# A change to a kernel

A Trainium2 kernel in Tile. Each change is traced through the code before it is run; then its result is given, and at the end why.

## The inputs

From the reference program:

~~~python
D_MODEL = 1024
BATCH = 1
SEQ = 1024
DEPTH = 1
DEC_BATCH = 1
DEC_SEQ = 64
PAST_LEN = 512
CHUNK = 64
Q_BLOCK = 128
NORM_EPS = 1e-6
SSM_D_INNER = 2 * D_MODEL
SSM_HEAD_DIM = 64
SSM_HEADS = SSM_D_INNER // SSM_HEAD_DIM
SSM_GROUPS = 4
SSM_HEADS_PER_GROUP = SSM_HEADS // SSM_GROUPS
SSM_D_STATE = 128
SSM_CONV = 4
SSM_CONV_DIM = SSM_D_INNER + 2 * SSM_GROUPS * SSM_D_STATE
DT_MIN = 1e-3
DT_MAX = 1e-1
ATT_HEADS = 8
ATT_HEAD_DIM = 64
ATT_QK_WIDTH = 2 * ATT_HEADS * ATT_HEAD_DIM
ATT_V_WIDTH = ATT_HEADS * 2 * ATT_HEAD_DIM
ROPE_THETA = 500000.0
ROT_DIM = ATT_HEAD_DIM // 4
D_FF = 2816
FFN_CONV = 3
IN_SIZES = (SSM_D_INNER, SSM_CONV_DIM, SSM_HEADS, ATT_QK_WIDTH, ATT_QK_WIDTH, ATT_V_WIDTH, D_MODEL, D_MODEL)
IN_WIDTH = sum(IN_SIZES)
kernel_name = "hybrid_ssd_diffattn_convffn_stream_step"
~~~

The reference program's inputs, by name, type and shape:

~~~text
x_prompt: float32 [1, 1024, 1024]
x_sample: float32 [1, 64, 1024]
cache_k: float32 [1, 1, 512, 16, 64]
cache_v: float32 [1, 1, 512, 8, 128]
state_ssm: float32 [1, 1, 32, 64, 128]
state_ssm_conv: float32 [1, 1, 3, 3072]
state_ffn_conv: float32 [1, 1, 2, 2816]
norm_mix_w: float32 [1, 1024]
w_in: float32 [1, 1024, 10272]
ssm_conv_w: float32 [1, 4, 3072]
ssm_conv_b: float32 [1, 3072]
ssm_dt_bias: float32 [1, 32]
ssm_a_log: float32 [1, 32]
ssm_d: float32 [1, 32]
ssm_norm_w: float32 [1, 2048]
q_norm_w: float32 [1, 64]
k_norm_w: float32 [1, 64]
lambda_q1: float32 [1, 64]
lambda_k1: float32 [1, 64]
lambda_q2: float32 [1, 64]
lambda_k2: float32 [1, 64]
subln_w: float32 [1, 128]
w_branch_ssm: float32 [1, 2048, 1024]
w_branch_attn: float32 [1, 1024, 1024]
w_out: float32 [1, 1024, 1024]
norm_ffn_w: float32 [1, 1024]
w_up: float32 [1, 1024, 5632]
ffn_conv_w: float32 [1, 3, 2816]
ffn_conv_b: float32 [1, 2816]
w_down: float32 [1, 2816, 1024]
~~~

## The kernel

This version passes the check below. Parts that the changes do not touch are left out, as marked.

~~~python
import math
from itertools import chain
from contextlib import ExitStack
import concourse.bass as bass
import concourse.tile as tile
from concourse import mybir
from concourse._compat import with_exitstack
F32 = mybir.dt.float32
R32 = mybir.dt.float32r
AF = mybir.ActivationFunctionType
ALU = mybir.AluOpType
AX = mybir.AxisListType
PSUM = bass.MemoryType.PSUM
DRAM = bass.MemoryType.DRAM
P = 128
D = 1024
KT = D // P
TP, TS = 1024, 64
T = TP + TS
PAST = 512
WIDE = ((0, 384), (384, 384), (768, 320))
HT = T // 2
# ... lines 23 to 33 left out
ORD = (0, 1, 5, 2, 3, 4, 6)
QW = T // 4
ROWS = dict(fa=4, fb=4, fu=4, fs=2, fp=3, fh=2)
PARTS = ("b11", "t2", "b21", "t3", "t1", "t4", "b22")
FPADW = 2 + TP + 2 + TS
# ... lines 39 to 51 left out
DEEP = 2
PROBS = 5
RAW = 6
IN_ROWS = dict(fs=2, fu=2, fp=4, fc=3, fx=2, ss=2)
ZS = 3
AHEAD_IN = 100
AHEAD = 100
ZR = 3
# ... lines 60 to 66 stand in the diff
         + [("z", i) for i in range(ZS)] + [x for i in range(ZS) for x in (*(("c", 4 * i + j) for j in range(4)), ("z", ZS + i))])
O_MIX, O_FFN, O_CW, O_CB, O_SN, O_D = 0, 8, 16, 112, 136, 152
O_QN, O_KN, O_FW, O_FB, O_CS = 168, 176, 184, 250, 272
O_FS, O_DTB, O_AL, O_SUB, O_LAM = 344, 388, 420, 452, 580
N_PRM = 836
@with_exitstack
def hybrid_layer(ctx: ExitStack, tc: tile.TileContext, xT, xt, prm, cst, rope, wvd, win, wbs, wba, wout, wup, wdn,
                 ckT, cv, st0, yT, kT, v, ssm, conv, ffn):
    nc = tc.nc
    V, S, G, PE = nc.vector, nc.scalar, nc.gpsimd, nc.tensor
    act = S.activation
    load = nc.sync.dma_start
    dram = ctx.enter_context(tc.tile_pool(name="dram", bufs=1, space=DRAM))
    cp = ctx.enter_context(tc.tile_pool(name="cp", bufs=1))
    def scratch(name, shape, dt=F32):
        return dram.tile(shape, dt, name=name, tag=name)
    q_st, k_st = (scratch(n, [2 * D, T]) for n in ("q_st", "k_st"))
    q_r, k_r = (scratch(n, [D, T]) for n in ("q_r", "k_r"))
    c_st = scratch("c_st", [2 * D, PAST])
    p_sc = {n: scratch(f"p_{n}", [4 * P, HT]) for n in ("t3", "t1", "t4", "b22", "b12")}
    m_sc, n_sc = scratch("m_sc", [D, T]), scratch("n_sc", [D, T])
    x_sc = scratch("x_sc", [3 * D, T])
    o_sc, y_sc = scratch("o_sc", [2 * D, T]), scratch("y_sc", [3 * D, T])
    z_sc, g_sc = scratch("z_sc", [2 * D, T]), scratch("g_sc", [2 * D, T])
    a_sc = scratch("a_sc", [9, 32, P])
    r_sc = scratch("r_sc", [9, P])
    h_sc = scratch("h_sc", [DFF, T])
    t_sc = scratch("t_sc", [DFF, T])
    par = cp.tile([P, N_PRM], F32, name="par")
    con = cp.tile([P, 4 * P], F32, name="con")
    ident, ones, tri, blk = (con[:, i * P : (i + 1) * P] for i in range(4))
    eps_t = cp.tile([P, 1], F32, name="eps_t")
    V.memset(eps_t, EPS)
    def col(o):
        return par[:, o : o + 1]
    pm = ctx.enter_context(tc.tile_pool(name="pm", bufs=2, space=PSUM))
    more, at_bank = (None, 0), 0
    def acc(w):
        nonlocal at_bank
        pool, n = more
        at_bank = (at_bank + 1) % (n + 2)
        pool, tag = (pool, "mx") if at_bank < n else (pm, "mm")
        t = pool.tile([P, 512], F32, name=tag, tag=tag)
        return t[:, :w]
    wp = tc.alloc_tile_pool(name="wp", bufs=1, side="right")
    extra, turn, ahead, quick = None, 0, AHEAD_IN, QUICK
    def weight_tiles(k, m, pool=None):
        nonlocal turn
# ... lines 115 to 117 left out
        w = p.tile([P, WMAX], F32, name="w_f", tag="w_f", bufs=b)
        hi = p.tile([P, WMAX], R32, name="w_hi", tag="w_hi", bufs=b)
# ... lines 120 to 128 left out
    def product(ps, terms):
        n = len(terms)
        for i, (a_hi, a_lo, b_hi, b_lo) in enumerate(terms):
            PE.matmul(ps, a_hi, b_hi, start=i == 0, stop=False)
            PE.matmul(ps, a_hi, b_lo, start=False, stop=False)
            PE.matmul(ps, a_lo, b_hi, start=False, stop=i == n - 1)
    def product_over(ps, w_hi, w_lo, rows_of):
        product(ps, [(w_hi[:, k], w_lo[:, k], *rows_of[k]) for k in range(KT)])
    def project(block, evac):
        w_hi, w_lo = weights(block, KT, P)
        for (c, w), rows_of in zip(CH, plain):
            ps = acc(w)
# ... lines 141 to 144 left out
    def units_of(name, s, at=None):
# ... lines 146 to 149 left out
    def branch(stage, side, src, wts, gates, adds, out, step=1):
        def next_to(m, c, w):
            tiles = []
            for d, r0 in ([(g_sc, gates)] if gates is not None else []) + [(d, 0) for d in adds]:
                t = side()[:, :w]
                load(out=t, in_=d[r0 + P * m : r0 + P * (m + 1), c : c + w])
                tiles.append(t)
# ... lines 157 to 161 left out
        for i, (c, w) in enumerate(CH):
            tiles = {(f"b{h + 1}{i // 2 + 1}", i % 2): units_of(f"b{h + 1}{i // 2 + 1}", i % 2) for h in range(2)}
            parts.append(k_rows(tiles, i // 2, i % 2))
            for k in range(0, KT, step):
                if stage is None:
                    for u, t in enumerate(tiles[f"b{k // 4 + 1}{i // 2 + 1}", i % 2]):
# ... lines 168 to 175 left out
        for ms in TURNS:
            wt = [weights(wts[m], KT, P) for m in ms]
            for (c, w), rows_of in zip(CH, parts):
                for m, (w_hi, w_lo) in zip(ms, wt):
                    beside = ready.pop((m, c)) if (m, c) in ready else next_to(m, c, w)
                    if gates == 0:
                        seen["tanh"] = act(beside[0], beside[0], AF.Tanh, scale=0.5)
                    to = beside[0] if beside else side()[:, :w]
                    ps = acc(w)
                    product_over(ps, w_hi, w_lo, rows_of)
                    with tc.high_priority(ahead):
                        if not beside:
# ... lines 188 to 190 left out
                        else:
                            V.tensor_tensor(out=beside[1], in0=beside[1], in1=ps, op=ALU.add)
                    if adds:
                        V.scalar_tensor_tensor(to, to, 1.0, beside[1], ALU.add, ALU.mult)
                        V.tensor_tensor(out=to, in0=to, in1=beside[2], op=ALU.add)
# ... lines 196 to 199 left out
    def run(gen):
        for _ in gen:
            pass
    def rstd_of(pool, out, mean, w, tag, scale=1.0, top=384, t=None):
        t = t or [pool.tile([P, top], F32, name=f"{tag}{i}", tag=f"{tag}{i}") for i in range(2)]
        u, r = (x[: out.shape[0], :w] for x in t)
        act(u, mean, AF.Ln, bias=eps_t[: out.shape[0]], scale=scale)
        act(r, u, AF.Exp, scale=-0.5)
        act(u, r, AF.Square, scale=math.sqrt(0.5 * scale))
        V.scalar_tensor_tensor(u, mean, EPS / scale, u, ALU.add, ALU.mult)
        V.scalar_tensor_tensor(out, u, -1.5, r, ALU.add, ALU.mult)
    dq = tc.alloc_tile_pool(name="dq", bufs=1)
    nacum, decs = (dq.tile([P, 9, 32], F32, name=n) for n in ("nacum", "decs"))
    dtt = dq.tile([P, 2, 9, 32], F32, name="dtt")
    dt_tok, dtw = dtt[:, 0], dtt[:, 1]
    conv_o = dq.tile([P, CONV_TILES, 6], F32, name="conv_o")
    xn_pool = tc.alloc_tile_pool(name="xn", bufs=1)
    xn = [[xn_pool.tile([P, KT, w], R32, name=f"xn_{u}{x}", tag=f"{u}{x}") for u in ("hi", "lo")] for x, (c, w) in enumerate(WIDE)]
# ... lines 218 to 220 left out
    ps1 = None
    psv = tc.alloc_tile_pool(name="psv", bufs=6, space=PSUM)
    more = psv, 6
    def stat(w):
        t = ps1.tile([P, 512], F32, name="st", tag="st")
        return t[:, :w]
    nx = tc.alloc_tile_pool(name="nx", bufs=1, side="right")
    st = tc.alloc_tile_pool(name="st", bufs=1, side="right")
# ... lines 229 to 232 left out
    with tc.high_priority(QUICK):
        load(out=par[:, :O_CW], in_=prm[:, :O_CW])
        V.tensor_scalar_mul(par[:, :O_CW], par[:, :O_CW], -1.0)
    load(out=par[:, O_DTB:O_AL], in_=prm[:, O_DTB:O_AL])
    def plain_rows():
        c = 0
        for x, w in enumerate(NORM):
# ... lines 240 to 244 left out
            for k in range(KT):
                hi, lo = (t[:, k, c % 384 : c % 384 + w] for t in xn[c // 384])
                act(hi, xc[:, k, :w], AF.Copy, scale=col(O_MIX + k))
# ... lines 248 to 253 left out
    def token_roots():
        V.memset(rtok, 1.0)
        for a, b in ROOTS:
            for i in range(a, b):
                n = min(P, T - i * P)
# ... lines 259 to 263 left out
    def staged(name):
        return st.tile([P, 384], F32, name=name, tag="zr", bufs=ZR)
    def values(f, w2, dt=None):
        m = 256 if dt is None else 272
        for i in range(9):
            n = min(P, T - i * P)
            ps = acc(m)[:n]
# ... lines 271 to 273 left out
            with tc.high_priority(quick or ahead):
                act(vo[:n], ps[:, :256], AF.Copy, scale=rtok[:n, i : i + 1])
                if dt is not None:
                    V.scalar_tensor_tensor(dt[:n, i, 16 * f : 16 * f + 16], ps[:, 256:], rtok[:n, i : i + 1],
                                           par[:n, O_DTB + 16 * f : O_DTB + 16 * f + 16], ALU.mult, ALU.add)
            load(out=v[P * i : P * i + n, 256 * f : 256 * (f + 1)], in_=vo[:n])
            yield
    V.memset(dtw[TS:, 8], 0.0)
    more_rows, roots = plain_rows(), token_roots()
    w2 = [weight_tiles(4, 272) for u in range(2)]
    with tc.high_priority(QUICK):
        for u, by in enumerate((1, 2)):
            next(more_rows)
            for k in range(0, 4, by):
                load(out=w2[u][0][:, k : k + by], in_=wvd[u].rearrange("p (k m) -> p k m", k=4)[:, k : k + by])
        for u, by in enumerate((1, 2)):
            w, hi, lo = w2[u]
            for k in range(0, 4, by):
                for _ in range(by):
                    next(more_rows)
                S.copy(hi[:, k : k + by], w[:, k : k + by])
                V.tensor_tensor(out=lo[:, k : k + by], in0=w[:, k : k + by], in1=hi[:, k : k + by], op=ALU.subtract)
    next(roots)
    by_k = lambda sets: [[t[:, k] for t in s[-2:]] for s in sets for k in range(4)]
    two = [values(0, by_k(w2), dtw)]
    ahead = QUICK
    next(two[0])
    ahead = AHEAD_IN
    with tc.high_priority(SOON):
        next(more_rows)
    next(roots)
    for _ in range(LEAD):
        next(two[0])
    two.append(values(1, by_k([weights(wvd[2 + u], 4, 272, p) for u, p in enumerate((extra, first))]), dtw))
    next(two[1])
    run(more_rows)
    run(roots)
    for i in range(8):
        for u in two:
            next(u, None)
        if i == 3:
            load(out=con, in_=cst)
            for a, b in ((O_CW, O_DTB), (O_AL, N_PRM)):
                load(out=par[:, a:b], in_=prm[:, a:b])
            for a, b, by in ((O_SN, O_SN + 4 * ZS, -1.0), (O_SN + 4 * ZS, O_D, -0.5), (O_QN, O_FW, -1.0)):
                V.tensor_scalar_mul(par[:, a:b], par[:, a:b], by)
    for u in two:
        run(u)
    quick = None
    psv.release()
    ps1 = s1.enter_context(tc.tile_pool(name="ps1", bufs=1, space=PSUM))
    more = s1.enter_context(tc.tile_pool(name="psx", bufs=5, space=PSUM)), 5
    first.release()
    extra.release()
    st.release()
    nx.release()
    extra = None
    un1 = tc.alloc_tile_pool(name="xq", bufs=1, side="right")
    st = tc.alloc_tile_pool(name="st", bufs=1, side="right")
    raw = tc.alloc_tile_pool(name="raw", bufs=1, side="right")
    un2 = None
    ps = stat(P)
    PE.matmul(ps[:9], rtok, ident, start=True, stop=True)
    S.copy(rt, ps[:9])
    load(out=r_sc, in_=rt)
    load(out=rrow, in_=r_sc.rearrange("a b -> (a b)")[:T].unsqueeze(0).to_broadcast([P, T]))
    w2 = [weights(win[B_V + u], 4, 256) for u in range(2)]
    third = values(2, by_k(w2))
# ... lines 342 to 344 left out
        w = wp.tile([P, WMAX], F32, name="w_f", tag="w_f", bufs=2)[:, :1024]
# ... lines 346 to 351 left out
    fourth = values(3, w3)
# ... lines 353 to 355 left out
        V.tensor_tensor(out=lo, in0=src, in1=hi, op=ALU.subtract)
# ... lines 357 to 361 left out
    for s in range(2):
        parts["t2", s] = units_of("t2", s, "b12")
    def raw_row(name):
        return raw.tile([P, T], F32, name=name, tag="raw", bufs=RAW)
    def rooted(k):
        x = [raw_row("xr") for _ in range(2)]
# ... lines 368 to 371 left out
        t, u = raw_row("xt1"), raw_row("xt3")
        (b11, b12), (b21, b22), (t1, t2), (t3, t4) = ((y[:, :HT], y[:, HT:]) for y in (*x, t, u))
# ... lines 374 to 377 left out
        V.tensor_tensor(out=t1, in0=b12, in1=b11, op=ALU.subtract)
        put("b21", b21)
        yield
        V.tensor_tensor(out=t2, in0=b22, in1=t1, op=ALU.subtract)
        V.tensor_tensor(out=t3, in0=b22, in1=b12, op=ALU.subtract)
        V.tensor_tensor(out=t4, in0=b21, in1=t2, op=ALU.subtract)
        put("t2", t2)
# ... lines 385 to 436 stand in the diff
    ahead = AHEAD
    raw.release()
    st.release()
    rr.release()
# ... lines 441 to 443 left out
    rows_r = tc.alloc_tile_pool(name="rg", bufs=1, side="right")
    def row(tag, name, dt=F32):
        if tag == "fa":
            return rows_l.tile([P, KT * P], dt, name=name, tag=tag, bufs=4)
        w = {"fp": HT + 6, "fc": HT + 3, "ss": T, "fs": 4 * P}.get(tag, HT)
        return rows_r.tile([P, w], dt, name=name, tag=tag, bufs=IN_ROWS[tag])
    def couple(t, n=2):
        return t[:, : n * QW].rearrange("p (a t) -> p a t", a=n)
    def left_parts(blocks, early=None, by=G, order=(0, 1, 2, 3)):
        a = []
        for src in blocks:
            w = wp.tile([P, WMAX], F32, name="w_f", tag="w_f", bufs=2)
# ... lines 456 to 459 left out
        s1, s2 = (row("fs", x)[:, :n] for x in ("ws1", "ws2"))
        by.tensor_tensor(out=s1, in0=q21, in1=q22, op=ALU.add)
        by.tensor_tensor(out=s2, in0=s1, in1=q11, op=ALU.subtract)
        def own(src):
            t = row("fa", "wh", R32)
# ... lines 465 to 467 left out
        def shared():
            t = [wp.tile([P, WMAX], R32, name=x, tag=x, bufs=2) for x in ("w_hi", "w_lo")]
            for i, src in enumerate((s1, q22)):
# ... lines 471 to 486 left out
        by.tensor_tensor(out=s2, in0=q12, in1=s2, op=ALU.subtract)
        hi, lo = (wp.tile([P, WMAX], R32, name=x, tag=x, bufs=2)[:, :n] for x in ("w_hi", "w_lo"))
        split(hi, lo, s2)
        yield 6, (hi, lo)
    def more_left(f):
        x = next(coming, None)
# ... lines 493 to 496 left out
    seen = {}
# ... lines 498 to 505 left out
    def load_part(n, at=None):
# ... lines 507 to 510 left out
    def in_pair(n):
        kind, j = INPUT[n]
        u1, u2 = row("fx" if n == 1 else "fu", "u1"), row("fu", "u2")
        banks, out = {}, {}
        def pile(key, p, s, start):
            if start:
                banks[key, s] = acc(W2[s])
            ps, w, b = banks[key, s], left[n][p], parts[PARTS[p], s]
# ... lines 519 to 526 stand in the diff
                out[r, c] = row("fp", "pre")
            a, w = O2[s], W2[s]
            if kind != "c":
                return [(out[r, c][:, a : a + w], slice(0, w))]
            if c == 0 or s == 0:
                return [(out[r, c][:, 3 + a : 3 + a + w], slice(0, w))]
            m = TP - HT - a
            return [(out[r, c][:, 3 + a : 3 + a + m], slice(0, m)), (out[r, c][:, 6 + a + m : 6 + a + w], slice(m, w))]
        def conv(r, c):
            f, pre, m = 2 * j + r, out[r, c], TP - HT
# ... lines 537 to 539 left out
            else:
                G.tensor_copy(pre[:, 0:3], out[r, 0][:, HT : HT + 3])
                G.tensor_copy(pre[:, m + 3 : m + 6], par[:, O_CS + 3 * f : O_CS + 3 * f + 3])
# ... lines 543 to 545 left out
            cc = row("fc", "cc")
            act(cc[:, :n], pre[:, :n], AF.Identity, bias=col(O_CB + f), scale=cw(0))
# ... lines 548 to 552 left out
            else:
                load(out=x_sc[P * f : P * (f + 1), HT:TP], in_=cc[:, :m])
                load(out=x_sc[P * f : P * (f + 1), TP:], in_=cc[:, m + 3 : HT + 3])
        def done(r, c):
            cs = slice(HT * c, HT * (c + 1))
            if kind == "c":
                if (r, c) == (1, 1):
                    return
                conv(r, c)
                if (r, c) == (1, 0):
                    conv(1, 1)
                return
            t = out[r, c][:, :HT]
            f = 2 * j + r
            if kind == "z":
                act(t, t, AF.Silu)
            else:
                if kind not in squares:
                    squares[kind] = row("ss", "ss")
                ss = squares[kind][:, cs]
                if (kind, c) not in begun_squares:
                    begun_squares.add((kind, c))
                    act(ss, t, AF.Square)
                else:
                    sq = row("fc", "sq")[:, :HT]
                    act(sq, t, AF.Square)
                    V.tensor_tensor(out=ss, in0=ss, in1=sq, op=ALU.add)
            load(out={"z": z_sc, "q": q_r, "k": k_r}[kind][P * f : P * (f + 1), cs], in_=t)
        at = yield
        for _ in range(14):
# ... lines 583 to 586 left out
            elif p == 1:
                seen["read"] = V.tensor_tensor(out=u2[:, us], in0=pile("b", p, s, True), in1=u1[:, us], op=ALU.add)
            elif p == 3:
                seen["read"] = V.tensor_tensor(out=u1[:, us], in0=pile("b", p, s, False), in1=u1[:, us], op=ALU.add)
            else:
# ... lines 592 to 594 left out
                for dst, x in to(r, c, s):
                    if u is None:
                        S.copy(dst, ps[:, x])
                    else:
                        seen["read"] = V.tensor_tensor(out=dst, in0=ps[:, x], in1=u[:, us][:, x], op=ALU.add)
# ... lines 600 to 605 stand in the diff
            now, due = due, (finish, prepare())
            if now is not None:
                with tc.issue_after(seen["read"].ins):
                    now[0](*now[1])
            yield
        with tc.issue_after(seen["read"].ins):
            due[0](*due[1])
        yield
    def finishing(kind):
        d, to, keep, wcol = {"q": (q_r, q_st, None, lambda j: wq8[:, j : j + 1]),
                             "k": (k_r, k_st, kT, lambda j: col(O_KN + j))}[kind]
        yield
        yield
# ... lines 619 to 625 stand in the diff
        def put(x, hi, j, n, c, w):
            rows_at = lambda y, r0: y[r0 + P * j : r0 + P * (j + n), c : c + w].rearrange("(j p) t -> p j t", p=P)
            if keep is not None:
                load(out=rows_at(keep, 0), in_=x)
            lo = x.bitcast(R32)
            split(hi, lo, x)
            for u, y in enumerate((hi, lo)):
                load(out=rows_at(to, D * u), in_=y.bitcast(F32))
        def part_of(j, c):
            def prepare():
                x = row("fx", "x")
                load(out=x, in_=d[P * j : P * (j + 1), c : c + HT])
                return x,
            def finish(x):
                V.scalar_tensor_tensor(x, x, wcol(j), rs[:, c : c + HT], ALU.mult, ALU.mult)
                put(x.unsqueeze(1), row("fc", "xh", R32)[:, :HT].unsqueeze(1), j, 1, c, HT)
            return prepare, finish
        def turned(c):
            def prepare():
                x, cosine = couple(row("fx", "x")), couple(row("fc", "rp"))
# ... lines 646 to 648 left out
            def finish(x, cosine):
                for j in range(2):
                    V.scalar_tensor_tensor(x[:, j], x[:, j], wcol(j), rs[:, c : c + QW], ALU.mult, ALU.mult)
                co, si = (cosine[:, i].unsqueeze(1).to_broadcast([P, 2, QW]) for i in range(2))
                t = row("fc", "rt")
# ... lines 654 to 660 left out
        yield from in_turn([part_of(j, c) for j in range(2, KT) for c in (0, HT)])
        for c in range(0, T, QW):
            yield from in_turn([turned(c)])
    def cached_keys():
        def part_of(j):
            def prepare():
                x = row("fx", "x")[:, :PAST]
                load(out=x, in_=ckT[P * j : P * (j + 1), :])
                return x,
            def finish(x):
                hi = row("fc", "xh", R32)[:, :PAST]
                split(hi, x.bitcast(R32), x)
                for u, y in enumerate((hi, x)):
                    load(out=c_st[D * u + P * j : D * u + P * (j + 1), :], in_=y.bitcast(F32))
            return prepare, finish
        yield from in_turn([part_of(j) for j in range(KT)])
    def begun_in(n):
# ... lines 678 to 683 stand in the diff
    left = {}
    coming = in_parts(0, early[0])
    for _ in range(7):
        more_left(0)
# ... lines 688 to 693 left out
        for at in both:
            pairs[i].send(at)
    for p, s in rest:
        pairs[0].send((p, s))
        if s == 1:
# ... lines 699 to 705 stand in the diff
        for at, (p, s) in enumerate(rest if n == 1 else [(p, s) for p in range(7) for s in range(2)]):
# ... lines 707 to 721 stand in the diff
    rows_l.release()
    un2.release()
    st = tc.alloc_tile_pool(name="st", bufs=1, side="right")
    s1.close()
    more = None, 0
    def gate_tiles(tiles):
        for j in tiles:
            def evac(ps, c, w):
# ... lines 730 to 732 left out
                else:
                    act(gt, ps, AF.Tanh, scale=0.5)
                seen["stored"] = load(out=g_sc[P * j : P * (j + 1), c : c + w], in_=gt)
            yield from project(win[B_G + j], evac)
    def z_tiles(tiles):
        for j in tiles:
            def evac(ps, c, w):
                zr = staged("zr")[:, :w]
                seen["tanh"] = act(zr, ps, AF.Tanh, scale=0.5)
                V.scalar_tensor_tensor(zr, zr, 1.0, ps, ALU.add, ALU.mult)
                seen["stored"] = load(out=z_sc[P * j : P * (j + 1), c : c + w], in_=zr)
            yield from project(win[B_Z + j], evac)
    def stream():
        for kind, which in ORDER:
            if kind == "g" and which[0] < KT:
                with tc.issue_after(seen["tanh"].ins):
# ... lines 749 to 751 left out
        for _ in CH:
            for u in two:
                yield next(u)
    filler, spare = stream(), 0.0
    def fill(rate):
        nonlocal spare
        spare += rate
        while spare > 0:
            w = next(filler, None)
            if w is None:
                break
            spare -= w / UNIT
    with (tc.tile_pool(name="ak", bufs=1) as ak, tc.tile_pool(name="at", bufs=1) as at,
          tc.tile_pool(name="psc", bufs=1, space=PSUM) as psc, tc.tile_pool(name="psa", bufs=1, space=PSUM) as pa):
        def head_tiles(h):
# ... lines 767 to 774 left out
            sides = ((0, 512), (512, T))
# ... lines 776 to 787 left out
            def values_of():
                load(out=v_t[:, :8], in_=v[0:TP, P * h : P * (h + 1)].rearrange("(a p) e -> p a e", p=P))
                load(out=v_t[:TS, 8], in_=v[TP:T, P * h : P * (h + 1)])
# ... lines 791 to 794 left out
            if h == 0:
# ... lines 796 to 799 left out
                later.append(cached)
# ... lines 801 to 808 left out
        def attend(h, i, tiles, o_t, ssq, s0):
            q_t, kh_t, kl_t, ch_t, cl_t, v_t, cv_t = tiles
            n = min(P, T - i * P)
            nk = P * (i + 1) if i < 8 else PAST + TS
            sm = at.tile([P, 2], F32, name="sm", tag="sm", bufs=4)
            mx = at.tile([P, 2], F32, name="mx", tag="mx", bufs=4)
            both = None
            sc = []
            for c in range(2):
# ... lines 818 to 823 left out
                sc.append(ps)
                for a in range(0, nk, 512):
# ... lines 826 to 830 left out
                    else:
                        r_hi, r_lo = kh_t[c][1][:, TP - 512 :], kl_t[c][1][:, TP - 512 :]
                    lhs = q_t[c][i // 4 > 0][:, P * i - 512 * (i > 3) : P * i - 512 * (i > 3) + n]
                    PE.matmul(ps[:n, a : a + b], lhs, r_hi, start=True, stop=False)
                    seen["scores"] = PE.matmul(ps[:n, a : a + b], lhs, r_lo, start=False, stop=True)
# ... lines 836 to 844 left out
            for c in range(2):
                p_t = at.tile([P, 1024], F32, name="p_t", tag="p_t", bufs=PROBS)
                dst = s0[:n, i : i + 1] if c == 0 else sm[:n, 0:1]
                act(p_t[:n, :nk], sc[c][:n, :nk], AF.Exp, bias=mx[:n, c : c + 1], accum_out=dst)
                pr.append(p_t)
            V.reciprocal(sm[:n, 1:2], sm[:n, 0:1])
# ... lines 851 to 855 left out
            for b0 in range(0, nb, 4):
                pt = pa.tile([P, 512], F32, name="pt", tag="pt", bufs=2)
                a4 = at.tile([P, 512], F32, name="a_t", tag="a_t", bufs=AT)
                a_t.append(a4)
                full = 0
                for b in range(b0, min(nb, b0 + 4)):
                    kw = min(P, nk - b * P)
                    PE.transpose(pt[:kw, (b - b0) * P : (b - b0) * P + n], pr[1][:n, b * P : b * P + kw], ident[:n, :n])
                    full += kw == P
                m3 = lambda x, k: x.rearrange("p (a b) -> p a b", b=P)[:, :k, :n]
                if full:
                    if (i + b0 // 4) % 2:
                        S.copy(m3(a4, full), m3(pt, full))
                    else:
# ... lines 870 to 875 stand in the diff
                if i < 8:
                    rhs = v_t[:, b]
                elif b < 4:
                    rhs = cv_t[:, b]
                else:
                    rhs = v_t[:TS, 8]
                PE.matmul(po[:n, :P], a_t[b // 4][:kw, b % 4 * P : b % 4 * P + n], rhs, start=b == 0, stop=b == nb - 1)
            S.copy(o_t[:n, i], po[:n, :P])
            act(po[:n, P : 2 * P], po[:n, :P], AF.Square, accum_out=ssq[:n, i : i + 1])
            yield
        def head_out(h, o_t, ssq, s0):
            ms, rs, t0, t1 = (at.tile([P, 9], F32, name=n, tag=n, bufs=2) for n in ("ms", "ors", "on0", "on1"))
            V.tensor_tensor(out=ms, in0=s0, in1=s0, op=ALU.mult)
            V.tensor_scalar(ms, ms, EPS * 128, None, ALU.mult)
            V.tensor_tensor(out=ms, in0=ms, in1=ssq, op=ALU.add)
            act(t0, ms, AF.Ln, scale=1.0 / 128)
            act(t0, t0, AF.Exp, scale=-0.5)
            V.tensor_scalar(ms, ms, -0.5 / 128, None, ALU.mult)
# ... lines 894 to 905 stand in the diff
                S.copy(hi, pt[:, :w])
# ... lines 907 to 912 stand in the diff
        with tc.issue_after(seen["stored"].ins):
            later.pop()()
        lam = at.tile([P, 4], F32, name="lam")
        lt = at.tile([P, 512], F32, name="lt", tag="a_t", bufs=AT)[:, :64]
        wsub = at.tile([P, P], F32, name="wsub")
        V.tensor_scalar_mul(wsub, par[:, O_SUB : O_SUB + P], 1.0 - LAMBDA_INIT)
        for i in range(2):
            a = O_LAM + 128 * i
            V.tensor_tensor(out=lt, in0=par[:, a : a + 64], in1=par[:, a + 64 : a + 128], op=ALU.mult)
            V.reduce_sum(lam[:, i : i + 1], lt, axis=AX.X)
            act(lam[:, i : i + 1], lam[:, i : i + 1], AF.Exp)
# ... lines 924 to 937 stand in the diff
                    tiles = head_tiles(h)
            elif h:
                tiles = head_tiles(h)
            o_t = at.tile([P, 9, P], F32, name="o_t", tag="o_t", bufs=2)
            ssq = at.tile([P, 9], F32, name="ssq", tag="ssq", bufs=2)
            s0 = at.tile([P, 9], F32, name="s0", tag="s0", bufs=2)
            V.memset(ssq, 1.0)
            V.memset(s0, 1.0)
# ... lines 946 to 965 stand in the diff
        def fetch(g, c, w):
            t = sin.tile([P, 6, 384], F32, name="in", tag="in", bufs=2)
            for u in range(2):
                load(out=t[:, u, :w], in_=x_sc[P * (16 + 4 * u + g) : P * (17 + 4 * u + g), c : c + w])
# ... lines 970 to 975 left out
        def ask(i, g, c, w, o):
            ch, h8 = (c + o) // P, slice(8 * g, 8 * g + 8)
            L = P if ch < 8 else TS
            bc = sin.tile([P, 8, P], F32, name="bc", tag="bc", bufs=4)
            load(out=bc[:, :, :L], in_=a_sc[ch, h8, :L].unsqueeze(0).to_broadcast([P, 8, L]))
            return bc
        def front(g, ch, o, bx, xs, bc):
            L = P if ch < 8 else TS
# ... lines 984 to 986 left out
            for u in range(2):
                half = slice(64 * u, 64 * u + 64)
                act(e2[half, :, :L], bc.rearrange("p (j u) t -> p u j t", u=2)[half, u, :, :L], AF.Exp)
            tr = psi.tile([P, 512], F32, name="tr", tag="tr")
            for j in range(4):
                PE.transpose(tr[:L, P * j : P * (j + 1)], xs[:, j, cs], ident)
            cb = psi.tile([P, 512], F32, name="cb", tag="cb")
            PE.transpose(cb[:L, 0:P], bx[:, 0, cs], ident)
            PE.matmul(cb[:L, P : P + L], bx[:, 0, cs], bx[:, 1, cs], start=True, stop=True)
# ... lines 996 to 999 left out
            tr3 = tr[:L].rearrange("p (e q) -> p e q", e=8).unsqueeze(1).to_broadcast([L, 2, 8, 64])
            V.tensor_tensor(out=xx[:L], in0=tr3, in1=dtt[:L, :, ch, h8].unsqueeze(3).to_broadcast([L, 2, 8, 64]), op=ALU.mult)
            G.affine_select(bc[:L, :, :L], bc[:L, :, :L], [[0, 8], [1, L]], ALU.is_ge, -1e30, base=0, channel_multiplier=-1)
            for e in range(8):
                act(bc[:L, e, :L], bc[:L, e, :L], AF.Exp, bias=nacum[:L, ch, 8 * g + e : 8 * g + e + 1])
            V.tensor_tensor(out=bc[:L, :, :L], in0=bc[:L, :, :L], in1=b_cb[:L, P : P + L].unsqueeze(1).to_broadcast([L, 8, L]), op=ALU.mult)
            return L, cs, bc, e2, b_cb, xdt, xw
        def back(g, ch, bx, y, state, start, L, cs, bc, e2, b_cb, xdt, xw):
            h8 = slice(8 * g, 8 * g + 8)
            yi = psi.tile([P, 4, P], F32, name="yi", tag="yi")
            for e in range(8):
                u = 64 * (e % 2)
                PE.matmul(yi[u : u + 64, e // 2, :L], xdt[:L, e], bc[:L, e, :L], start=True, stop=True)
            if ch == 8:
                state = start
            if state is not None:
                ye = pss.tile([P, 4, P], F32, name="ye", tag="ye")
                for j in range(4):
                    PE.matmul(ye[:, j, :L], state[:, P * j : P * (j + 1)], bx[:, 1, cs], start=True, stop=True)
# ... lines 1019 to 1023 left out
            PE.matmul(up, b_cb[:L, :P], xw[:L].rearrange("p e q -> p (e q)"), start=True, stop=True)
# ... lines 1025 to 1027 left out
            else:
                G.tensor_tensor(out=new.rearrange("p (e q) -> p e q", e=8), in0=state.rearrange("p (e q) -> p e q", e=8),
                                in1=decs[:, ch, h8].unsqueeze(2).to_broadcast([P, 8, 64]), op=ALU.mult)
                V.tensor_tensor(out=new, in0=new, in1=up, op=ALU.add)
            if ch >= 7:
                ends.append((ssm[ch - 7, :, 512 * g : 512 * (g + 1)], new))
# ... lines 1034 to 1041 left out
        def normed(g, c, w, xs, zt, y):
            ps = psi.tile([P, 512], F32, name="gst", tag="cb")[:, :w]
            PE.matmul(ps, ones, zt[:, 0], start=True, stop=True)
            rs = sp.tile([P, 384], F32, name="grs", tag="grs", bufs=2)[:, :w]
            with tc.high_priority(ahead):
                S.copy(rs, ps)
            rstd_of(sp, rs, rs, w, "gn", (1.0 if g < ZS else 0.25) / 512)
            return rs
        def scaled(g, c, w, xs, zt, y, rs):
            for j in range(4):
                V.scalar_tensor_tensor(y[:, j], y[:, j], col(O_SN + 4 * g + j), rs, ALU.mult, ALU.mult)
# ... lines 1053 to 1061 left out
            for u, t in enumerate((zt, y)):
# ... lines 1063 to 1065 left out
        def scan():
            spans = [(g, c, w) for g in range(4) for c, w in WIDE]
            steps = [(i, g, c, w, o) for i, (g, c, w) in enumerate(spans) for o in range(0, w, P)]
            got, due = [fetch(*x) for x in spans[:2]], None
            asked = [ask(*x) for x in steps[:3]]
            gates = [fetch_z(*x) for x in spans[:2]]
            def begin(n):
                if n == len(steps):
                    return None
                if n and n + 2 < len(steps):
                    asked.append(ask(*steps[n + 2]))
                i, g, c, w, o = steps[n]
                return front(g, (c + o) // P, o, *got[i], asked[n])
            coming = begin(0)
            for n, (i, g, c, w, o) in enumerate(steps):
                now, coming = coming, begin(n + 1)
                while ends:
                    d, t = ends.pop()
# ... lines 1084 to 1093 left out
                if o == 1 * P and due is not None:
                    rs = normed(*due)
                if o == 2 * P and due is not None:
                    scaled(*due, rs)
                    if i + 1 < len(spans):
                        gates.append(fetch_z(*spans[i + 1]))
                if c + o + P >= min(c + w, T):
# ... lines 1101 to 1104 left out
                    if i + 2 < len(spans):
                        got.append(fetch(*spans[i + 2]))
# ... lines 1107 to 1117 left out
        def branch_tiles():
            nonlocal bs
            bs = tc.alloc_tile_pool(name="bs", bufs=1, side="right")
            yield from branch(None, side, o_sc, wba, D, (), store(m_sc), 4)
            yield from branch(None, side, y_sc[: 2 * D], wbs[0], None, (), store(n_sc), 4)
        bs, late = None, chain(filler, branch_tiles())
        for i in scan():
            if i == BRANCH_AT and late is not None:
                filler, late = late, None
            fill(SCAN_STEPS)
        load(out=conv, in_=conv_o)
# ... lines 1129 to 1132 left out
    def unit(pool, tag):
# ... lines 1134 to 1156 left out
    def row(tag, name, dt=F32):
        w = {"fa": 4 * QW, "fb": 4 * QW + 8, "fp": 2 * QW + 4}.get(tag, 2 * QW)
        return rows.tile([P, w], dt, name=name, tag=tag, bufs=ROWS[tag])
# ... lines 1160 to 1164 left out
        w = wp.tile([P, WMAX], F32, name="w_f", tag="w_f", bufs=2)[:, :1024]
# ... lines 1166 to 1176 left out
        w_hi, w_lo = kept[m]
# ... lines 1178 to 1198 left out
    def norm(q):
        ps = psf.tile([P, 512], F32, name="st2", tag="st2")[:, :QW]
# ... lines 1201 to 1203 left out
        rs = t[1][:, :QW]
# ... lines 1205 to 1212 left out
    def differences(s):
        (b11, b21), (b12, b22) = x1[s], x1[2 + s]
        t2 = unit(*home[("t3", "b22")[s], 1][0]).bitcast(F32)
        V.tensor_tensor(out=b11, in0=b12, in1=b11, op=ALU.subtract)
        V.tensor_tensor(out=t2, in0=b22, in1=b11, op=ALU.subtract)
        part("t2", s, t2)
        yield
        V.tensor_tensor(out=b12, in0=b22, in1=b12, op=ALU.subtract)
# ... lines 1221 to 1224 left out
        V.tensor_tensor(out=b21, in0=b21, in1=t2, op=ALU.subtract)
# ... lines 1226 to 1248 left out
    third, fourth, firsts = norm(2), norm(3), differences(0)
# ... lines 1250 to 1266 left out
    def pair(f):
# ... lines 1268 to 1274 left out
        def pile(key, p, s, start):
# ... lines 1276 to 1278 left out
            for k in range(4):
                c = slice(P * k, P * (k + 1))
                for i, (x, y) in enumerate(((0, 0), (0, 1), (1, 0))):
                    PE.matmul(ps, w[x][:, c], b[y][:, k], start=start and k == i == 0, stop=k == 3 and i == 2,
                              skip_group_check=not start)
# ... lines 1284 to 1297 left out
        at = yield
# ... lines 1299 to 1335 left out
    for at in early + rest[0]:
# ... lines 1337 to 1339 left out
    for at in early:
        pairs[1].send(at)
    for at in rest[1]:
# ... lines 1343 to 1351 left out
        V.tensor_tensor(out=b11, in0=b12, in1=b11, op=ALU.subtract)
        V.tensor_tensor(out=b12, in0=b22, in1=b12, op=ALU.subtract)
        V.tensor_tensor(out=b22, in0=b22, in1=b11, op=ALU.subtract)
        V.tensor_tensor(out=b21, in0=b21, in1=b22, op=ALU.subtract)
# ... lines 1356 to 1358 left out
    parts, held, spare = {}, {}, []
# ... lines 1360 to 1366 left out
        load(out=raw, in_=d[r : r + P * n, QW * (2 * c + s) : QW * (2 * c + s + 1)].rearrange("(k p) t -> p k t", p=P))
        split(hi, lo, raw)
        parts[g, s, p] = hi, lo
        held[s, p] = at
# ... lines 1371 to 1389 left out
    def down_pair(i):
# ... lines 1391 to 1407 left out
        at = yield
        while at is not None:
# ... lines 1410 to 1416 left out
            for k in range(n):
                c = slice(P * k, P * (k + 1))
                for j, (y, z) in enumerate(((0, 0), (0, 1), (1, 0))):
                    PE.matmul(ps, w[y][:, c], b[z][:, k], start=start and k == j == 0, stop=k == n - 1 and j == 2,
                              skip_group_check=not start)
# ... lines 1422 to 1438 left out
                V.tensor_tensor(out=quadrant(5, "fp")[:, qs], in0=banks["d", s], in1=u1[:, qs], op=ALU.add)
# ... lines 1440 to 1447 left out
    for f in range(1, FT):
        coming = up_parts(f + 1) if f + 1 < FT else down_parts(0)
        u = pairs[1] if f == 1 else begun(f)
        steps = [(p, s) for p in range(7) for s in range(2)]
        if f == 1:
            steps = [(p, s) for p in (1, 3, 4, 5, 6) for s in range(2)]
        elif f + 1 == FT:
            steps = [(p, s) for s in range(2) for p in range(7)]
# ... lines 1456 to 1458 left out
        for at, (p, s) in enumerate(steps):
# ... lines 1460 to 1471 left out
    load(out=ffn, in_=ffn_o)
    spare.append(None)
    for i in range(4 * len(DOWN)):
# ... lines 1475 to 1478 left out
        steps = [(p, s) for p in range(7) for s in range(2)] if i % 4 in (1, 2) else [(p, s) for s in range(2) for p in ORD]
# ... lines 1480 to 1551 left out
def unpack(got):
# ... lines 1553 to 1558 left out
    st = ssm.reshape(2, P, 32, 64).transpose(0, 2, 3, 1)
# ... lines 1560 to 1564 left out
def kernel(**inputs):
# ... lines 1566 to 1572 left out
    for name, a in pack(inputs).items():
        arrays[f"in_{name}_dram"] = a
        args.append(nc.dram_tensor(f"in_{name}_dram", a.shape, _mybir.dt.from_np(a.dtype), kind="ExternalInput").ap())
    for i, (shape, dtype) in enumerate(_OUTS):
        dt = _mybir.dt.from_np(_np.dtype(dtype))
        args.append(nc.dram_tensor(f"out_{i}_dram", shape, dt, kind="ExternalOutput").ap())
# ... lines 1579 to 1582 left out
~~~

## The check

Each version is built for the chip and then run in the instruction-level simulator with its race detector on. The run must end, and the outputs must be finite and agree with the reference within bounds. A version can fail by a data race, a semaphore race, a deadlock, NaN or inf, wrong values, a read of memory that it has not written, or a refusal by the build. The simulator fills memory that was never written with NaN and refuses most reads of bytes that still belong to an earlier tile. Tile gives a tile its slot at its first write; tiles of one tag take their slots in the order in which the code first writes them, while other ready work may be reordered; a deadlock over slots is found when the kernel is built.

## Change 1, to the kernel above

~~~diff
--- before.py
+++ after.py
@@ -60,7 +60,7 @@
 LAST = 200
 FIRST = 4
 ATT_STEPS = 0.45
-SCAN_STEPS = 1.5
+SCAN_STEPS = 1.4
 BRANCH_AT = 4
 ORDER = (("g", (15, 14)), ("z", range(4 * ZS, 16)), ("g", range(13, 7, -1)), ("g", range(7, 1, -1)))
 INPUT = ([(k, i) for k in "qk" for i in range(4)]
@@ -385,52 +385,9 @@
         for n, y in (("t3", t3), ("t1", t1), ("t4", t4), ("b22", b22), ("b12", b12)):
             load(out=p_sc[n][P * k : P * (k + 1), :], in_=y)
         yield
-    def steps():
-        four = [raw_row(n) for n in ("da", "af")]
-        da, e, t = (four[0][:, 288 * i : 288 * (i + 1)].rearrange("p (a b) -> p a b", b=32) for i in range(3))
-        tail = raw_row("dt2")
-        t2 = tail[:, :288].rearrange("p (a b) -> p a b", b=32)
-        u = dtw
-        act(e, u, AF.Abs)
-        act(e, e, AF.Exp, scale=-1.0)
-        V.tensor_scalar_add(t, e, 2.0)
-        V.reciprocal(t, t)
-        V.tensor_tensor(out=t, in0=t, in1=e, op=ALU.mult)
-        V.tensor_tensor(out=t2, in0=t, in1=t, op=ALU.mult)
-        V.tensor_scalar(e, t2, 1.0 / 17, None, ALU.mult)
-        for n in (15, 13, 11, 9, 7, 5, 3):
-            V.scalar_tensor_tensor(e, e, 1.0 / n, t2, ALU.add, ALU.mult)
-        V.scalar_tensor_tensor(e, e, 1.0, t, ALU.add, ALU.mult)
-        V.tensor_scalar_max(u, u, 0.0)
-        V.scalar_tensor_tensor(dt_tok, e, 2.0, u, ALU.mult, ALU.add)
-        an = tail[:, 288:320]
-        act(an, par[:, O_AL : O_AL + 32], AF.Exp)
-        V.scalar_tensor_tensor(da, dt_tok, -1.0, an.unsqueeze(1).to_broadcast([P, 9, 32]), ALU.mult, ALU.mult)
-        V.memset(da[TS:, 8, :], 0.0)
-        flat = lambda x: x.rearrange("p a b -> p (a b)")
-        pa = acc(288)
-        PE.matmul(pa, tri, flat(da), start=True, stop=True)
-        V.tensor_scalar(flat(nacum), pa, -1.0, None, ALU.mult)
-        pl = acc(288)
-        PE.matmul(pl, ones, flat(da), start=True, stop=True)
-        act(flat(decs), pl, AF.Exp)
-        V.tensor_tensor(out=flat(dtw), in0=pl, in1=flat(nacum), op=ALU.add)
-        act(dtw, dtw, AF.Exp)
-        V.tensor_tensor(out=dtw, in0=dtw, in1=dt_tok, op=ALU.mult)
-        af = four[1][:32]
-        for c, w in WIDE:
-            pf = acc(512)
-            for i in range(c // P, -(-(c + w) // P)):
-                n = min(P, T - i * P)
-                PE.matmul(pf[:32, i * P - c : i * P - c + n], da[:n, i], tri[:n, :n], start=True, stop=True)
-            V.tensor_copy(af[:, c : c + w], pf[:32, :w])
-        load(out=a_sc[:8].rearrange("c h t -> h c t"), in_=af[:, :TP].rearrange("h (c t) -> h c t", t=P))
-        load(out=a_sc[8, :, :TS], in_=af[:, TP:T])
     making = chain(*(rooted(k) for k in range(4)))
-    for i, u in enumerate(chain(third, fourth)):
+    for u in chain(third, fourth):
         next(making, None)
-        if i == 9:
-            steps()
     run(making)
     wq8 = cp.tile([P, 8], F32, name="wq8")
     V.tensor_scalar_mul(wq8, par[:, O_QN : O_QN + 8], 0.125)
@@ -519,8 +476,8 @@
             for k in range(4):
                 c = slice(P * k, P * (k + 1))
                 for i, (x, y) in enumerate(((0, 0), (0, 1), (1, 0))):
-                    PE.matmul(ps, w[x][:, c], b[y][:, k], start=start and k == i == 0, stop=k == 3 and i == 2,
-                              skip_group_check=not start)
+                    seen["mm"] = PE.matmul(ps, w[x][:, c], b[y][:, k], start=start and k == i == 0, stop=k == 3 and i == 2,
+                                           skip_group_check=not start)
             return ps
         def to(r, c, s):
             if (r, c) not in out:
@@ -600,6 +557,56 @@
                 if s == 1:
                     done(r, c)
             at = yield
+    def steps():
+        flat = [four[:, 288 * i : 288 * (i + 1)] for i in range(3)] + [row("fx", "dt2")[:, :288]]
+        da, e, t, t2 = (x.rearrange("p (a b) -> p a b", b=32) for x in flat)
+        u = dtw
+        act(e, u, AF.Abs)
+        act(e, e, AF.Exp, scale=-1.0)
+        V.tensor_scalar_add(t, e, 2.0)
+        V.reciprocal(t, t)
+        V.tensor_tensor(out=t, in0=t, in1=e, op=ALU.mult)
+        V.tensor_tensor(out=t2, in0=t, in1=t, op=ALU.mult)
+        yield
+        V.tensor_scalar(e, t2, 1.0 / 17, None, ALU.mult)
+        for n in (15, 13, 11, 9, 7, 5, 3):
+            V.scalar_tensor_tensor(e, e, 1.0 / n, t2, ALU.add, ALU.mult)
+        yield
+        V.scalar_tensor_tensor(e, e, 1.0, t, ALU.add, ALU.mult)
+        V.tensor_scalar_max(u, u, 0.0)
+        V.scalar_tensor_tensor(dt_tok, e, 2.0, u, ALU.mult, ALU.add)
+        an = four[:, 864:896]
+        act(an, par[:, O_AL : O_AL + 32], AF.Exp)
+        V.scalar_tensor_tensor(da, dt_tok, -1.0, an.unsqueeze(1).to_broadcast([P, 9, 32]), ALU.mult, ALU.mult)
+        V.memset(da[TS:, 8, :], 0.0)
+        yield
+        flat = lambda x: x.rearrange("p a b -> p (a b)")
+        pa = stat(288)
+        with tc.issue_after(seen["mm"].ins):
+            PE.matmul(pa, tri, flat(da), start=True, stop=True)
+        V.tensor_scalar(flat(nacum), pa, -1.0, None, ALU.mult)
+        yield
+        pl = stat(288)
+        with tc.issue_after(seen["mm"].ins):
+            PE.matmul(pl, ones, flat(da), start=True, stop=True)
+        act(flat(decs), pl, AF.Exp)
+        V.tensor_tensor(out=flat(dtw), in0=pl, in1=flat(nacum), op=ALU.add)
+        act(dtw, dtw, AF.Exp)
+        V.tensor_tensor(out=dtw, in0=dtw, in1=dt_tok, op=ALU.mult)
+        yield
+        for c, w in WIDE:
+            af = row("fc", "af")[:32, :w]
+            pf = stat(512)
+            with tc.issue_after(seen["mm"].ins):
+                for i in range(c // P, -(-(c + w) // P)):
+                    n = min(P, T - i * P)
+                    PE.matmul(pf[:32, i * P - c : i * P - c + n], da[:n, i], tri[:n, :n], start=True, stop=True)
+            V.tensor_copy(af, pf[:32, :w])
+            m = (min(c + w, TP) - c) // P
+            load(out=a_sc[c // P : c // P + m].rearrange("c h t -> h c t"), in_=af[:, : P * m].rearrange("h (c t) -> h c t", t=P))
+            if c + w > TP:
+                load(out=a_sc[8, :, :TS], in_=af[:, P * m : P * m + TS])
+            yield
     def in_turn(items):
         due = None
         for prepare, finish in items:
@@ -619,7 +626,8 @@
         rs = squares[kind]
         for c, w in WIDE:
             ps = stat(w)
-            PE.matmul(ps, blk, rs[:, c : c + w], start=True, stop=True)
+            with tc.issue_after(seen["mm"].ins):
+                PE.matmul(ps, blk, rs[:, c : c + w], start=True, stop=True)
             t = [row("fx", "n1") for _ in range(2)]
             rstd_of(None, rs[:, c : c + w], ps, w, "qn", 1.0 / 64, t=t)
             yield
@@ -678,6 +686,7 @@
         u = in_pair(n)
         next(u)
         return u
+    four = row("ss", "st")
     early = [plain_left(0), plain_left(1)]
     for n in ("t3", "t1", "t4", "b22"):
         load_part(n)
@@ -699,7 +708,7 @@
             more_left(1)
     while len(left[1]) < 7:
         more_left(1)
-    beside = cached_keys()
+    beside = chain(steps(), cached_keys())
     for n in range(1, len(INPUT)):
         coming = in_parts(n + 1) if n + 1 < len(INPUT) else iter(())
         u = pairs[1] if n == 1 else begun_in(n)
@@ -707,15 +716,15 @@
             u.send((p, s))
             if s == 1:
                 more_left(n + 1)
-            if at % 2 == 0:
+            if at % 4 == 0:
                 next(beside, None)
             if n + 1 == len(INPUT) and (p, s) == (1, 1):
                 load_part("b12")
         while n + 1 < len(INPUT) and len(left[n + 1]) < 7:
             more_left(n + 1)
         del left[n]
-        if n in (3, 7):
-            beside = chain(beside, finishing("q" if n == 3 else "k"))
+        if n == 3:
+            beside = chain(beside, finishing("q"), finishing("k"))
     run(beside)
     plain = [k_rows(parts, c, s) for c in range(2) for s in range(2)]
     rows_r.release()
@@ -870,6 +879,7 @@
                         V.tensor_copy(m3(a4, full), m3(pt, full))
                 else:
                     V.tensor_copy(a4[:TS, :n], pt[:TS, :n])
+            yield
             po = pa.tile([P, 512], F32, name="po", tag="pt", bufs=2)
             for b in range(nb):
                 kw = min(P, nk - b * P)
@@ -894,12 +904,16 @@
             V.tensor_tensor(out=ms, in0=ms, in1=t0, op=ALU.mult)
             V.tensor_tensor(out=t1, in0=ms, in1=t0, op=ALU.mult)
             V.scalar_tensor_tensor(rs, t1, 1.5, t0, ALU.add, ALU.mult)
+            for i in range(9):
+                n = min(P, T - i * P)
+                V.scalar_tensor_tensor(o_t[:n, i], o_t[:n, i], rs[:n, i : i + 1], wsub[:n], ALU.mult, ALU.mult)
+            yield
+            yield
             for b0 in range(0, 9, 4):
                 pt = pa.tile([P, 512], F32, name="pt2", tag="pt", bufs=2)
                 top = min(9, b0 + 4)
                 for i in range(b0, top):
                     n = min(P, T - i * P)
-                    V.scalar_tensor_tensor(o_t[:n, i], o_t[:n, i], rs[:n, i : i + 1], wsub[:n], ALU.mult, ALU.mult)
                     PE.transpose(pt[:, (i - b0) * P : (i - b0) * P + n], o_t[:n, i], ident[:n, :n])
                 w = min(T, top * P) - b0 * P
                 hi, lo = (at.tile([P, 512], R32, name=n, tag="a_t", bufs=AT)[:, :w] for n in ("oh", "ol"))
@@ -907,6 +921,7 @@
                 V.tensor_tensor(out=lo, in0=pt[:, :w], in1=hi, op=ALU.subtract)
                 for u, t in enumerate((hi, lo)):
                     load(out=o_sc[D * u + P * h : D * u + P * (h + 1), b0 * P : b0 * P + w], in_=t.bitcast(F32))
+                yield
         fill(FIRST)
         later = []
         tiles = head_tiles(0)
@@ -924,14 +939,18 @@
         nlam = at.tile([P, 1], F32, name="nlam")
         V.tensor_tensor(out=nlam, in0=lam[:, 1:2], in1=lam[:, 0:1], op=ALU.subtract)
         V.tensor_scalar_add(nlam, nlam, -LAMBDA_INIT)
-        waiting = []
-        def settle(n):
+        waiting, ended = [], iter(())
+        def settle(n, rate=0.0):
+            nonlocal ended
             while len(waiting) > n:
                 unit, done = waiting.pop(0)
+                next(unit)
+                with tc.issue_after(seen["scores"].ins):
+                    fill(rate)
                 run(unit)
                 if done is not None:
-                    late.append(done)
-        late = []
+                    run(ended)
+                    ended = done()
         for h in range(8):
             if h == 1:
                 with tc.issue_after(seen["row"].ins):
@@ -946,20 +965,16 @@
             for x, i in enumerate(ATT_ORDER):
                 unit = attend(h, i, tiles, o_t, ssq, s0)
                 next(unit)
-                while late:
-                    late.pop(0)()
+                next(ended, None)
                 done = None
                 if i == ATT_ORDER[-1]:
                     done = lambda h=h, o=o_t, q=ssq, s=s0: head_out(h, o, q, s)
                 waiting.append((unit, done))
-                settle(DEEP)
-                with tc.issue_after(seen["scores"].ins):
-                    fill(ATT_STEPS)
+                settle(DEEP, ATT_STEPS)
                 if h == 0 and x < 3:
                     seen["row"] = seen["stored"]
         settle(0)
-        for f in late:
-            f()
+        run(ended)
     with (tc.tile_pool(name="sin", bufs=1) as sin, tc.tile_pool(name="sp", bufs=1) as sp,
           tc.tile_pool(name="psi", bufs=1, space=PSUM) as psi, tc.tile_pool(name="pss", bufs=1, space=PSUM) as pss):
         more = psi, 1
~~~

### Trace

1. Hunks in order.
 - `SCAN_STEPS` 1.5 becomes 1.4: the filler rate during the scan.
 - `steps()` and its call at `i == 9` leave the third/fourth value loop. Four raw-tag tiles and five `acc` tiles go.
 - `pile` stores each matmul in `seen["mm"]`.
 - A generator `steps()` appears. It uses `four` (tag `ss`, bufs 2), `dt2` (tag `fx`, bufs 2), `af` (tag `fc`, bufs 3) and `stat` (tag `st`, one bank).
 - The `blk` matmul in `finishing` gains `issue_after(seen["mm"].ins)`.
 - `four = row("ss", "st")` is made before the pairs.
 - `beside` becomes `chain(steps(), cached_keys())`, advanced at `at % 4` instead of `at % 2`. Both `finishing` generators are chained at n = 3.
 - `attend` gains a yield between the transposes and `po`.
 - `head_out` becomes a generator, with its `o_t` scaling moved up.
 - `settle` does `next(unit)`, `fill(rate)`, `run(unit)`; `late` gives way to `ended`.

2. Shapes in `four`. Tag `ss` has width T = 1088. Three views of 288 reach column 864, and `an = four[:, 864:896]` ends at 896, so it fits without overlap. `dt2` is HT = 544 wide and 288 is used. Each 288 equals 9 × 32. `flat` is first a list, unpacked into `da, e, t, t2` at once, and becomes the lambda only later. All are F32 SBUF operands on ScalarE and VectorE, which is legal.

3. Are the bytes written before they are read? `act(e, u, AF.Abs)` reads `dtw`, filled by `values(0, ..., dtw)` and `values(1, ..., dtw)`, both drained by `for u in two: run(u)`, with `V.memset(dtw[TS:, 8], 0.0)` for the tail. `e`, `t`, `t2`, `da` and `an` are each written in full before use. `con` and `par[:, O_AL:]` are loaded at `i == 3` of the earlier loop. Columns 896 to 1088 of `four` are never read. This closes.

4. Three `ss` tiles meet two slots: `four`, `squares["q"]`, `squares["k"]`. Does the third wait for ever? INPUT gives q for n = 0..3 and k for n = 4..7. `squares["q"]` is first written in pair 0 and `four` at the first `next(beside)` in n = 1. `squares["k"]` is first written in pair 4, so `four` must have had its last reader by then.
 `steps()` yields 8 times: after `t2`, after the series, after `da`, after `nacum`, after `dtw`, and three times for WIDE. From n = 2 each pair gives 14 values of `at`, hence 4 advances (0, 4, 8, 12). Even with none from n = 1 (the length of `rest` is left out), n = 2 and n = 3 give 8, and the last pf matmuls are emitted before the eighth yield. So every reader of `four` is traced before `squares["k"]` is written, and none of them depends on it. No cycle.

5. `finishing("k")` is now chained at n = 3, before any k row exists. Could `rs = squares[kind]` raise KeyError or read unfinished sums? The generator runs lazily. Ahead of it stand 8 advances of `steps`, 9 of `cached_keys` (8 items plus the closing yield), and `finishing("q")` with 2 + 3 + 13 + 4 × 2 = 26. That is 43. By the end of n = 7 at most 4 × 7 = 28 advances have happened. The earliest start is therefore about n = 11, after pair 7 has summed all squares and stored `k_r`. `finishing("q")` starts after 17 advances, in n = 5 at the earliest, while q ends at n = 3. Need in all is 69; the 25 pairs give about 99, and `run(beside)` drains the rest before `rows_r.release()`.

6. Tag `fx`. Pair 1 holds `u1` in `fx`, and `dt2` takes the second slot, read last in the second stretch of `steps`. No third `fx` tile comes until `cached_keys`, at the ninth advance. Pair 1 can give at most 4, so pair 1 has ended by then. From there the two-deep `in_turn` has both slots.

7. Tag `fc`, bufs 3. One `af` per WIDE part is written, copied out by DMA and dropped before the yield. The later `finishing("k")` now overlaps convolution pairs (n from 11), which write `cc` in `fc`. In `turned`, `cosine` is held across a yield. A `cc` then takes a second slot, reads `pre`, already computed, and leaves with its store; it waits on nothing in `finish`. The rest of the `turned` body (654 to 660) and of `conv` (548 to 552) is left out. The printed lines show `rp` and `rt` held together, two slots of three, so no closed wait is visible.

8. PSUM of `steps`. `stat(288)` is 1152 bytes and `stat(512)` is 2048, one bank each. With one slot, `pl` waits for the readers of `pa`, and `pf` for those of `pl`; those readers never need the later matmul. For c = 768, w = 320, i runs 6, 7, 8 with offsets 0, 128, 256 and n = 128, 128, 64, ending at 320. Each matmul is a whole group with `start=True`; the Trainium skill's PSUM page says first_mm clears bits in the bank and not data, so the earlier columns survive.

9. `issue_after(seen["mm"].ins)`: is the key set? Pair 0 calls `pile` before the n = 1 loop, so yes. The edge points to an already traced matmul, so by itself, slot waits apart, it cannot make a cycle.

10. Stores to `a_sc`. c = 0: m = 3, rows 0..2. c = 384: m = 3, rows 3..5. c = 768: m = (1024 − 768) / 128 = 2, rows 6..7 from `af[:, :256]`, then `a_sc[8, :, :64]` from columns 256..320. All of what `ask` reads, `a_sc[ch, h8, :L]`, is covered.

11. `settle` and `attend`. After the first `next(unit)`, does the second have a yield left? The new one precedes `po`, so no StopIteration. Across it live the `a_t` tiles of one unit only; `fill` uses neither `a_t` nor `pt`, and `run(unit)` follows in the same trip. `pt` is already copied to `a4`, so no `pt` slot is held.
 The first two trips of head 0 (x = 0 and 1) get no fill, but `fill(FIRST)` has set `seen["stored"]`, already used at `later.pop()()`, so `seen["row"]` exists.

12. `head_out` over time. The last unit of head h is popped at x = 1 of head h + 1, setting `ended`. x = 2 scales `o_t`, x = 3 passes the second yield, and x = 4, 5, 6 do b0 = 0, 4, 8. At x = 6 the last chunk has w = 1088 − 1024 = 64, matching one transpose of n = 64. Old `o_t`, `ssq` and `s0` are read last here, and the third set (bufs 2) is first written in head h + 2. The scaling covers `o_t[:n, i]` for all nine i before any transpose. `settle(0)` and `run(ended)` finish head 7 inside the pools.

13. Fill totals: 70 fills of 0.45 instead of 72, so slightly more filler moves to the scan. `late` is bound there afresh as `chain(filler, branch_tiles())`, keeping gates ahead of the branch. The drain after the scan (1129 to 1132) and `UNIT` are left out; 1.4 against 1.5 alters only where the same generator is cut, provided it is drained. Tiles z 12..15 stand second in ORDER, well before group 3 is fetched.

14. Weighing. No printed line gives a failure. Step 8 leaves bank reuse to tile tracking, and steps 7 and 13 lean on left-out lines. The riskiest new access is the `ss` slot that `four` shares with `squares["k"]`; it closes because `steps()` ends within 8 advances, no later than the end of n = 3. The forecast is a pass.

Verdict before the run: it passes the check (chance of passing: 87 in 100).

### Result

The version passed the check. It also gave the right result on a Trainium2 chip.

## Why change 1 passed

A near version deadlocked:

~~~text
DeadlockException: Deadlock detected!
Tile b1201_8551 (needed by I-8552, InstDMACopy from kernel.py::466) is waiting for a slot of tag 'b1201' (without tag= or offset=, a tile's tag is its name) of pool 'xq' (bufs=1); all of that tag's slots are held by t201_925.
Tile b1211_8556 (needed by I-8557, InstDMACopy from kernel.py::466) is waiting for a slot of tag 'b1211' (without tag= or offset=, a tile's tag is its name) of pool 'xq' (bufs=1); all of that tag's slots are held by t211_927.
Tile n1_2830 (needed by I-2832, InstActivation from kernel.py::207) is waiting for a slot of tag 'fx' of pool 'rg' (bufs=2); all of that tag's slots are held by n1_2829, x_2648.
[cut]
~~~

From that version to this one:

~~~diff
--- before.py
+++ after.py
@@ -725,5 +725,5 @@
         del left[n]
         if n == 3:
-            beside = chain(finishing("q"), finishing("k"), beside)
+            beside = chain(beside, finishing("q"), finishing("k"))
     run(beside)
     plain = [k_rows(parts, c, s) for c in range(2) for s in range(2)]
~~~

The place where it could most easily have broken is tag `fx`, bufs 2. `in_turn` yields with one prepared tile still unfinished: `now, due = due, (finish, prepare())`. `finishing` takes two `fx` tiles at once: `t = [row("fx", "n1") for _ in range(2)]`. The line that keeps this safe is `beside = chain(beside, finishing("q"), finishing("k"))`. It runs `cached_keys` through its closing `due[0](*due[1])` before either `finishing` begins, so both slots can be freed.

The near version put both `finishing` generators first. By the end of n = 3, `steps()` was over (8 advances) and `cached_keys` had begun, so one loaded `x` was held with its `finish` suspended until both `finishing` generators ended. The message shows the slots: `n1_2830`, needed by an `InstActivation`, waits for tag `fx`, held by `n1_2829` and `x_2648`. The second `n1` needs the slot of `x`, whose last readers stand later in code order and cannot go ahead: the first of them writes an `xh` tile of tag `fc`, which in code order comes behind the `fc` tiles of `finishing`, and those need `n1`. `x_2648` is likely the `cached_keys` tile, since no other `in_turn` had yet run. The waits for `b1201` and `b1211` are likely consequences.

The rule, slots given at first write and in code order within a tag, comes from the check's description; the message fits it. The near version yielded no program for the chip.

The trace in hindsight. Step 5 decided it: it lists 9 advances of `cached_keys` ("8 items plus the closing yield") ahead of `finishing`.

Step 1 is false: "Four raw-tag tiles" go. The removed code has two from `("da", "af")` and one `dt2`, so three. Step 12 also errs in part, without effect: at x = 6 only `o_t` is still read, while `ssq` and `s0` are read last at x = 2, in the stretch of `head_out` before its first yield.

The gap is in step 6: it stops at "the two-deep `in_turn` has both slots" and never tests the pair of `n1` tiles, nor why the suspended `x` must finish first. Step 14 named the `ss` slot as riskiest instead.

The 8, 9, 26, 43, 28 and 70 recount correctly. The "about 99" rests on the unprinted length of `rest`.

Steps 7 and 13 rested on left-out lines, as stated. Step 11 also assumed an unprinted first yield in `attend`. The result settles these for this build.

To carry over. When a change reorders chained generators that share a pool tag, check which tiles a generator suspended at its yield still holds, and whether the generator put in front needs more slots than remain.
